# A change to a kernel

A Trainium2 kernel in Tile. Each change is traced through the code before it is run; then its result is given, and at the end why.

## The inputs

From the reference program:

~~~python
D_MODEL = 1024
BATCH = 1
SEQ = 1024
DEPTH = 1
PLE_DIM = 256
ATTN_HEADS = 8
ATTN_KV_HEADS = 2
ATTN_HEAD_DIM = 64
ATTN_GROUPS = ATTN_HEADS // ATTN_KV_HEADS
WINDOW = 128
ATTN_BLOCK = 128
ROPE_THETA = 10000.0
DN_HEADS = 4
DN_HEAD_DIM = 128
DN_CONV = 4
DN_CHUNK = 64
D_FF = 4 * D_MODEL
EPS = 1e-6
ATTN_Q = ATTN_HEADS * ATTN_HEAD_DIM
ATTN_KV = ATTN_KV_HEADS * ATTN_HEAD_DIM
DN_W = DN_HEADS * DN_HEAD_DIM
MIX_WIDTH = ATTN_Q + DN_W
SPLIT_SIZES = (ATTN_Q, ATTN_KV, ATTN_KV, DN_W, DN_W, DN_W, DN_W, DN_HEADS, DN_HEADS)
D_IN = sum(SPLIT_SIZES)
CONV_CH = 3 * DN_W
D_MIX = D_MODEL
POOL_WINDOWS = (2, 4, 8, 16)
POOL_GROUPS = len(POOL_WINDOWS)
POOL_CH = 64
POOL_WIDTH = POOL_GROUPS * POOL_CH
MAX_WIN = max(POOL_WINDOWS)
HGRN_WIDTH = D_MIX - POOL_WIDTH
HGRN_HEAD_DIM = 128
HGRN_HEADS = HGRN_WIDTH // HGRN_HEAD_DIM
CHUNK = 64
D_FF_2 = 4 * D_MODEL
RMS_EPS = 1e-5
IN_WIDTH = POOL_WIDTH + 4 * HGRN_WIDTH
_drawn_inputs = setup_inputs
def setup_inputs(seed=0):
    out = dict(first_inputs(seed))
    for name, value in second_inputs(seed + 1).items():
        if name != "x":
            out[name + "_2"] = value
    return out
def setup_inputs(seed=0):
    import zlib
    import numpy as np
    out = dict(_drawn_inputs(seed))
    spreads = {}
    factors = {'norm_mix': 3.431,
     'dn_norm': 5.731,
     'sinks': 64.0,
     'norm_mlp': 8.507,
     'norm_ple': 200.0,
     'p': 6.068,
     'w_ple_gate': 8.0,
     'w_ple_proj': 6.09}
    for name, (base, spread) in spreads.items():
        noise = np.random.default_rng([zlib.crc32(name.encode()), seed]).standard_normal(out[name].shape)
        drawn = base * np.exp(spread * noise) if base else spread * noise
        out[name] = __import__('jax').numpy.asarray(drawn.astype(out[name].dtype))
    for name, factor in factors.items():
        out[name] = (out[name] * factor).astype(out[name].dtype)
    return out
~~~

## The kernel

This version passes the check below. Parts that the changes do not touch are left out, as marked.

~~~python
import numpy as np
from contextlib import ExitStack
import concourse.bass as bass
import concourse.tile as tile
from concourse import mybir
from concourse._compat import with_exitstack
F32 = mybir.dt.float32
F32R = mybir.dt.float32r
I32 = mybir.dt.int32
ACTF = mybir.ActivationFunctionType
ALU = mybir.AluOpType
AX = mybir.AxisListType
S = 1024
D = 1024
KD = D // 128
H = 512
NC = S // 128
# ... lines 18 to 38 left out
def block_kernel(ctx: ExitStack, tc: tile.TileContext, A):
    nc = tc.nc
    V, SC, G, PE = nc.vector, nc.scalar, nc.gpsimd, nc.tensor
    const = ctx.enter_context(tc.tile_pool(name="const", bufs=1))
# ... lines 43 to 57 stand in the diff
        return psm.tile([128, H], F32, tag="m", name="m")
    def axps():
        return psx.tile([128, H], F32, tag="x", name="x")
    def sm(w, tag):
        return tl(pt, tag, 3, w)
    def tap(name, t):
        if TAPS is not None and name in TAPS:
# ... lines 65 to 69 left out
    def small(name, i=0, n=1):
        a = COLS[name][0] + i
        return smalls[:, a:a + n]
    def cst(name):
        a, b = CC[name]
        return consts[:, a:b]
    ident, ones, triu, slow = cst("ident"), cst("ones"), cst("triu"), cst("slow")
    def mask(l):
        return cst("masks")[:, l * 128:(l + 1) * 128]
    def b4(ap, n=4):
        return ap.unsqueeze(1).to_broadcast([128, n, 128])
    def g4(t, n=4):
        return t.rearrange("p (a b) -> p a b", a=n)
    def col4(ap3):
        return ap3.to_broadcast([128, ap3.shape[1], 128])
    def hs(h):
# ... lines 86 to 94 stand in the diff
        hi, lo = tl(pw, "wh", 3, 1024, F32R), tl(pw, "wl", 3, 1024, F32R)
        split(raw, hi, lo)
        return hi, lo
    def acc(ps, w, off, x):
        whi, wlo = w
        for k, (xh, xl) in enumerate(x):
            s = slice(off + k * 128, off + (k + 1) * 128)
            PE.matmul(ps, whi[:, s], xh, start=(k == 0), stop=False)
            PE.matmul(ps, whi[:, s], xl, start=False, stop=False)
            PE.matmul(ps, wlo[:, s], xh, start=False, stop=(k == len(x) - 1))
    def rsqrt(v, r, a):
        V.tensor_scalar(r.bitcast(I32), v.bitcast(I32), 1, None, ALU.arith_shift_right)
        V.tensor_scalar(r.bitcast(I32), r.bitcast(I32), -1.0, float(0x5F3759DF), ALU.mult, ALU.add)
        for _ in range(3):
            V.tensor_tensor(a, r, r, ALU.mult)
            V.scalar_tensor_tensor(a, v, -0.5, a, ALU.mult, ALU.mult)
            V.scalar_tensor_tensor(r, a, 1.5, r, ALU.add, ALU.mult)
        return r
    def rms(x, eps):
        a = tt("ac")
        SC.activation(a, x[0], ACTF.Square)
        for k in range(1, KD):
            sq = tt("sq")
            SC.activation(sq, x[k], ACTF.Square)
            V.tensor_tensor(a, a, sq, ALU.add)
        ps = axps()
        for c in range(4):
            PE.matmul(ps[:, c:c + 1], a[:, cs(c)], ones[:, 0:1], start=True, stop=True)
        v, r, w = sm(4, "v4"), sm(4, "r4"), sm(4, "a4")
        V.tensor_scalar(v, ps[:, 0:4], 1.0 / D, eps, ALU.mult, ALU.add)
        rsqrt(v, r, w)
        d = tt("ac")
        V.tensor_tensor(g4(d), b4(ident), col4(r.unsqueeze(2)), ALU.mult)
        ps = axps()
        PE.matmul(ps, ones, d, start=True, stop=True)
        return ps
    def normed(x, gname, eps):
        r = rms(x, eps)
        u = []
        for k in range(KD):
# ... lines 135 to 153 stand in the diff
            for _ in t:
                pass
    def weave(tasks, width, fill=None, rate=1.0):
        tasks, live, due = list(tasks), [], 0.0
        while tasks or live:
            while tasks and len(live) < width:
                live.append(tasks.pop(0))
                if len(live) > 1:
                    break
            for t in list(live):
                if next(t, "end") == "end":
                    live.remove(t)
            due += rate
            while due >= 1:
                due -= 1
                if fill is not None:
                    next(fill, None)
        if fill is not None:
            run(fill)
    def mix_new(name):
        return {"d": dram.tile([D, S], F32, name=name), "u": {}}
    def mix_out(mix, i, h, f, direct):
        if direct:
            hi, lo = tu(), tu()
# ... lines 178 to 181 left out
    def mix_in(mix, h):
        x = []
        for i in range(KD):
            if (h, i) not in mix["u"]:
                f = tt("f")
                nc.scalar.dma_start(out=f, in_=mix["d"][cs(i), hs(h)])
                hi, lo = tu(), tu()
                split(f, hi, lo)
# ... lines 190 to 197 stand in the diff
        if row is not None:
            V.tensor_tensor(v, v, row, ALU.mult)
            V.tensor_tensor(v, v, row, ALU.mult)
        V.tensor_scalar(v, v, 1.0 / 128, eps, ALU.mult, ALU.add)
        rsqrt(v, r, a)
        if row is not None:
            V.tensor_tensor(r, r, row, ALU.mult)
        G.tensor_tensor(g4(o), g4(o), col4(r.unsqueeze(2)), ALU.mult)
        yield
# ... lines 207 to 227 stand in the diff
    V.memset(wba.bitcast(F32), 0.0)
    w3 = wba.rearrange("p (k c) -> p k c", k=KD)
# ... lines 230 to 236 stand in the diff
        for k in range(KD):
            PE.matmul(ps, wba[:, cs(k)], u[h][k][0], start=(k == 0), stop=False)
            PE.matmul(ps, wba[:, cs(k)], u[h][k][1], start=False, stop=(k == KD - 1))
        SC.copy(baF[0:16, :], ps[0:16, :])
        for c in range(4):
            o = (4 * h + c) * 8
            PE.matmul(baT[:, o:o + 8], baF[0:16, cs(c)], cst("sel")[0:16, :], start=True, stop=True)
# ... lines 244 to 250 left out
    tmp, tmp3 = c3("tmp")
# ... lines 252 to 257 left out
    SC.activation(tmp, tmp, ACTF.Exp, scale=-1.0)
    zz, _ = c3("zz")
# ... lines 260 to 262 left out
    z2, _ = c3("z2")
# ... lines 264 to 273 left out
    ps = axps()
    PE.matmul(ps[:, 0:32], triu, gg, start=True, stop=True)
    PE.matmul(ps[:, 32:64], slow, gg, start=True, stop=True)
    PE.matmul(ps[:, 64:96], ones, gg, start=True, stop=True)
    dec, dec3 = c3("dec", 96)
    SC.activation(dec, ps[:, 0:96], ACTF.Exp)
    eG3, ekd3, dl3 = dec3[:, 0:8], dec3[:, 8:16], dec3[:, 16:24]
    neg, neg3 = c3("neg")
# ... lines 282 to 312 stand in the diff
        for jj in range(2):
# ... lines 314 to 321 stand in the diff
            m, nm, den, s2 = sm(2, "am"), sm(2, "an"), sm(2, "ad"), sm(2, "as")
            sk = small("sinks", kv * 4 + 2 * jj, 2)
            V.tensor_reduce(m, e3, AX.X, ALU.max)
            V.tensor_tensor(m, m, sk, ALU.max)
            V.tensor_scalar(nm, m, -1.0, None, ALU.mult)
            for i in range(2):
                SC.activation(e3[:, i], e3[:, i], ACTF.Exp, bias=nm[:, i:i + 1], accum_out=s2[:, i:i + 1])
            V.tensor_tensor(den, sk, m, ALU.subtract)
            SC.activation(den, den, ACTF.Exp)
            V.tensor_tensor(den, den, s2, ALU.add)
# ... lines 332 to 334 left out
            yield
            pp = axps()
# ... lines 337 to 350 stand in the diff
            in_=f[r, :].rearrange("p (i t) -> p i t", i=4),
        )
    tails = const.tile([128, 36], F32, name="tails")
# ... lines 354 to 373 stand in the diff
            r = tt("r")
            SC.activation(r, t, ACTF.Sigmoid)
            G.tensor_tensor(t, t, r, ALU.mult)
# ... lines 377 to 383 stand in the diff
        flat = lambda t3: t3[:, c0:c0 + 4, j]
        if j == 0 and h == 0:
            tap("qF", qF)
            tap("kF", kF)
# ... lines 388 to 394 stand in the diff
        n2, rn, w8 = sm(8, "n2"), sm(8, "rn"), sm(8, "w8")
        V.tensor_scalar(n2, ps[:, 0:8], 1e-6, None, ALU.add)
        rsqrt(n2, rn, w8)
        kn, bb, qs = sm(4, "kn"), sm(4, "bb"), sm(4, "qs")
        V.tensor_tensor(kn, n2[:, 4:8], rn[:, 4:8], ALU.mult)
# ... lines 400 to 432 stand in the diff
        for l in range(1, 7):
            px = axps()
            for c in range(4):
                PE.transpose(px[:, cs(c)], X[:, cs(c)], ident)
# ... lines 437 to 443 stand in the diff
            pz = axps()
            for c in range(4):
                PE.matmul(pz[:, cs(c)], T[:, cs(c)], Y[:, cs(c)], start=True, stop=True)
            V.tensor_tensor(X, X, pz, ALU.subtract)
            yield
# ... lines 449 to 473 stand in the diff
        pq = axps()
        for c in range(4):
            yield
            if st is not None:
                PE.matmul(pq[:, cs(c)], qF[:, cs(c)], st, start=True, stop=True)
                pv = axps()
                PE.matmul(pv[:, 0:128], wT[:, cs(c)], st, start=True, stop=True)
# ... lines 481 to 487 stand in the diff
                V.scalar_tensor_tensor(new, st, dl3[:, c0 + c, j:j + 1], pk[:, 0:128], ALU.mult, ALU.add)
            st = new
        states[j] = st
        yield
# ... lines 492 to 504 stand in the diff
            x, t = delta_in(j, h)
            yield from t
            i_[j, h] = x
    def after(fill, key, make):
# ... lines 509 to 559 stand in the diff
        def __call__(self):
# ... lines 561 to 642 stand in the diff
    SC.activation(lbm, lbm, ACTF.Exp)
    V.reciprocal(lbs, lbm)
    V.tensor_tensor(lbm, lbm, lbs, ALU.mult)
    V.tensor_tensor(lbs, lbm, lbm, ALU.subtract)
    V.tensor_scalar(lbm, lbs, -1.0, 1.0, ALU.mult, ALU.add)
    mix = mix_new("mix2")
# ... lines 649 to 798 stand in the diff
    i = np.arange(128)
    def put(name, v):
        c[: v.shape[0], CC[name][0]:CC[name][0] + v.shape[1]] = v
    put("ident", np.eye(128))
    put("ones", np.ones((128, 128)))
# ... lines 804 to 809 left out
        same = (i[:, None] // (2 * b)) == (i[None, :] // (2 * b))
# ... lines 811 to 823 left out
def _rope():
    inv = (1.0 / (np.float32(10000.0) ** (np.arange(32, dtype=np.float32) * np.float32(2.0 / 64)))).astype(np.float32)
    ang = (np.arange(S, dtype=np.float32)[:, None] * inv[None, :]).astype(np.float32).astype(np.float64)
    cos, sin = np.cos(ang).T.astype(np.float32), np.sin(ang).T.astype(np.float32)
# ... lines 828 to 835 left out
def _arrays(x, p, norm_mix, w_in, conv_w, a_log, dt_bias, dn_norm, sinks, w_o, norm_mlp, w_up, w_down,
# ... lines 837 to 850 left out
    a["w_in"] = _pack(np.concatenate(cols, 1))
    a["w_ba"] = w[:, 2816:2824].reshape(8, 128, 8).transpose(1, 0, 2).reshape(128, 64)
    wo = w_o[0]
    rows = []
    for j in range(4):
        rows += [wo[j * 64:(j + 1) * 64], wo[(4 + j) * 64:(5 + j) * 64]]
# ... lines 857 to 863 stand in the diff
        cols += [w2[:, 256 + 768 * i + 128 * j:256 + 768 * i + 128 * (j + 1)] for i in range(4)]
    a["w_in_2"] = _pack(np.concatenate(cols, 1))
    a["w_out_2"] = _pack(w_out_2[0])
    a["w_up_2"], a["w_down_2"] = _pack(w_up_2[0]), _pack_down(w_down_2[0])
# ... lines 868 to 896 left out
~~~

## The check

Each version is built for the chip and then run in the instruction-level simulator with its race detector on. The run must end, and the outputs must be finite and agree with the reference within bounds. A version can fail by a data race, a semaphore race, a deadlock, NaN or inf, wrong values, a read of memory that it has not written, or a refusal by the build. The simulator fills memory that was never written with NaN and refuses most reads of bytes that still belong to an earlier tile. Tile gives a tile its slot at its first write; tiles of one tag take their slots in the order in which the code first writes them, while other ready work may be reordered; a deadlock over slots is found when the kernel is built.

## Change 1, to the kernel above

~~~diff
--- before.py
+++ after.py
@@ -43,15 +43,34 @@
     pt = ctx.enter_context(tc.tile_pool(name="pt", bufs=2))
     pw = ctx.enter_context(tc.tile_pool(name="pw", bufs=3))
     pu = ctx.enter_context(tc.tile_pool(name="pu", bufs=32))
+    ph = ctx.enter_context(tc.tile_pool(name="ph", bufs=1))
+    pd = ctx.enter_context(tc.tile_pool(name="pd", bufs=2))
     psm = ctx.enter_context(tc.tile_pool(name="psm", bufs=2, space=bass.MemoryType.PSUM))
     psx = ctx.enter_context(tc.tile_pool(name="psx", bufs=6, space=bass.MemoryType.PSUM))
     dram = ctx.enter_context(tc.tile_pool(name="dram", bufs=1, space=bass.MemoryType.DRAM))
-    def scope(name):
-        return tc.tile_pool(name=name, bufs=1, reuse_waits="tile")
     def tl(pool, tag, bufs, w=H, dt=F32):
         return pool.tile([128, w], dt, tag=tag, name=tag, bufs=bufs)
     def tt(tag):
         return tl(pt, tag, TBUFS[tag])
+    def ty(w=H):
+        return tl(ph, "y", 9)
+    def tz():
+        return tl(ph, "z", 4)
+    def tx():
+        return tl(ph, "x", 4, H + 3)
+    def td(i, dt=F32):
+        return tl(pd, f"d{i}", 1 if i == 11 else 2, dt=dt)
+    turn = [0, 0]
+    def tr(dt=F32):
+        turn[0] = (turn[0] + 1) % 11
+        return td(turn[0], dt)
+    def tmp_():
+        turn[1] = (turn[1] + 1) % 3
+        return td(11 if turn[1] == 2 else 10)
+    def th(h, k):
+        if h == 0:
+            return tx()[:, 0:H] if k < 4 else ty() if k < 7 else tz()
+        return ty() if k < 5 else tz()
     def tu():
         return pu.tile([128, H], F32R, tag="u", name="u")
     def mmps():
@@ -86,9 +105,9 @@
         return slice(h * H, (h + 1) * H)
     def cs(c):
         return slice(c * 128, (c + 1) * 128)
-    def split(src, hi, lo):
+    def split(src, hi, lo, eng=V):
         SC.copy(hi, src)
-        V.tensor_tensor(lo, src, hi.bitcast(F32), ALU.subtract)
+        eng.tensor_tensor(lo, src, hi.bitcast(F32), ALU.subtract)
     def load_w(src):
         raw = tl(pw, "wr", 2, 1024)
         nc.sync.dma_start(out=raw, in_=src)
@@ -135,19 +154,24 @@
             f = tt("f")
             V.scalar_tensor_tensor(f, x[k], small(gname, k), r, ALU.mult, ALU.mult)
             hi, lo = tu(), tu()
-            split(f, hi, lo)
+            split(f, hi, lo, G if k % 2 else V)
             u.append((hi, lo))
         return u
-    def proj(u, srcs, evac, halves=(0, 1), between=None):
-        for i in range(0, len(srcs), 2):
-            ws = [load_w(s) for s in srcs[i:i + 2]]
-            for h in halves:
-                for j, w in enumerate(ws):
+    def proj(u, srcs, evac, halves=(0, 1), head=0, tail=0, between=None):
+        n = len(srcs)
+        two = lambda a, b: [range(i, min(i + 2, b)) for i in range(a, b, 2)]
+        steps = [(g, (h,)) for h in halves for g in two(0, head)]
+        steps += [(g, halves) for g in two(head, n - tail)]
+        steps += [(g, (h,)) for h in halves for g in two(n - tail, n)]
+        for g, hv in steps:
+            ws = [load_w(srcs[i]) for i in g]
+            for h in hv:
+                for i, w in zip(g, ws):
                     ps = mmps()
                     acc(ps, w, 0, u[h])
-                    evac(i + j, h, ps)
+                    evac(i, h, ps)
                     yield
-                if between is not None and h == 0 and i + 2 >= len(srcs):
+                if between is not None and h == 0 and g[-1] == n - 1:
                     between()
     def run(*tasks):
         for t in tasks:
@@ -190,8 +214,8 @@
                 mix["u"][h, i] = (hi, lo)
             x.append(mix["u"][h, i])
         return x
-    def head_out(pool, o, eps, gcol, gate, mix, i, h, direct, row=None):
-        sq = tl(pool, "tmp", NTMP)
+    def head_out(new, o, eps, gcol, gate, mix, i, h, direct, row=None):
+        sq = new()
         SC.activation(sq, o, ACTF.Square)
         v, r, a = sm(4, "hv"), sm(4, "hr"), sm(4, "ha")
         V.tensor_reduce(v, g4(sq), AX.X, ALU.add)
@@ -207,21 +231,18 @@
         ps = axps()
         for c in range(4):
             PE.transpose(ps[:, cs(c)], o[:, cs(c)], ident)
-        f = tl(pool, "tmp", NTMP)
+        f = new()
         V.scalar_tensor_tensor(f, ps, gcol, gate, ALU.mult, ALU.mult)
         mix_out(mix, i, h, f, direct)
     mix = mix_new("mix1")
     u = []
-    with scope("x0") as px:
-        for h in range(2):
-            x = []
-            for k in range(KD):
-                t = tl(px, "x", 16)
-                nc.sync.dma_start(out=t, in_=A["xT"][cs(k), hs(h)])
-                x.append(t)
-            u.append(normed(x, "norm_mix", 1e-6))
-    e1 = ctx.enter_context(ExitStack())
-    p1 = e1.enter_context(scope("p1"))
+    for h in range(2):
+        x = []
+        for k in range(KD):
+            t = th(h, k)
+            nc.sync.dma_start(out=t, in_=A["xT"][cs(k), hs(h)])
+            x.append(t)
+        u.append(normed(x, "norm_mix", 1e-6))
     rawba = const.tile([128, 64], F32, name="rawba")
     nc.scalar.dma_start(out=rawba, in_=A["w_ba"])
     wba = tl(pw, "wh", 3, 1024, F32R)
@@ -230,7 +251,7 @@
     r3 = rawba.rearrange("p (k c) -> p k c", k=KD)
     SC.copy(w3[:, :, 0:8], r3)
     V.tensor_tensor(w3[:, :, 8:16], r3, w3[:, :, 0:8].bitcast(F32), ALU.subtract)
-    baF = tl(p1, "y", 9)
+    baF = tmp_()
     baT = axps()
     for h in range(2):
         ps = mmps()
@@ -282,31 +303,32 @@
     V.tensor_scalar(neg, dec[:, 0:32], -1.0, None, ALU.mult)
     tap("gg", gg)
     tap("beta", beta)
-    def attn_in(pool):
-        cosT, sinT = tl(pool, "cos", 1, S), tl(pool, "sin", 1, S)
-        nc.scalar.dma_start(out=cosT, in_=A["cos"])
-        nc.scalar.dma_start(out=sinT, in_=A["sin"])
-        dst = [tl(pool, f"qk{i}", 1, S) for i in range(5)]
-        vT = tl(pool, "vT", 1, S)
+    def attn_in():
+        cosT, sinT = [td(0), td(0)], [td(6), td(6)]
+        for h in range(2):
+            nc.scalar.dma_start(out=cosT[h], in_=A["cos"][:, hs(h)])
+            nc.scalar.dma_start(out=sinT[h], in_=A["sin"][:, hs(h)])
+        dst = [[td(i), td(i)] for i in (1, 2, 3, 7, 8, 9)]
         def ev(i, h, ps):
-            x = tl(pool, "e", 1)
+            x = tmp_()
             SC.activation(x, ps, ACTF.Copy, scale=0.125 if i < 4 else 1.0)
             pp = axps()
+            d = dst[i][h]
             if i < 5:
                 PE.matmul(pp, cst("perm"), x, start=True, stop=True)
                 t = tt("r")
-                V.tensor_tensor(t, pp, sinT[:, hs(h)], ALU.mult)
-                G.tensor_tensor(x, x, cosT[:, hs(h)], ALU.mult)
-                G.tensor_tensor(dst[i][:, hs(h)], x, t, ALU.add)
+                V.tensor_tensor(t, pp, sinT[h], ALU.mult)
+                G.tensor_tensor(x, x, cosT[h], ALU.mult)
+                G.tensor_tensor(d, x, t, ALU.add)
             else:
                 for c in range(4):
                     PE.transpose(pp[:, cs(c)], x[:, cs(c)], ident)
-                SC.copy(vT[:, hs(h)], pp)
-        return (dst[:4], dst[4], vT), proj(u, [A["w_in"][16 + i] for i in range(6)], ev)
-    def attn(pool, qr, kr, vT, n, kv):
-        w = 128 if n == 0 else 256
-        k0 = n * 128 + 128 - w
-        nb = w // 128
+                SC.copy(d, pp)
+        return (dst[:4], dst[4], dst[5]), proj(u, [A["w_in"][16 + i] for i in range(6)], ev)
+    def attn(qr, kr, vT, n, kv):
+        blocks = [n] if n == 0 else [n - 1, n]
+        nb = len(blocks)
+        w = nb * 128
         r = slice(kv * 64, kv * 64 + 64)
         am = cst("amask")[:, 256 - w:256].unsqueeze(1).to_broadcast([128, 2, w])
         po = axps()
@@ -314,8 +336,13 @@
             ps = axps()
             p3 = ps[:, :2 * w].rearrange("p (j k) -> p j k", j=2)
             for i in range(2):
-                PE.matmul(p3[:, i], qr[2 * jj + i][r, cs(n)], kr[r, k0:k0 + w], start=True, stop=True)
-            e = tl(pool, "prob", 4)
+                q = qr[2 * jj + i][n // 4][r, cs(n % 4)]
+                if n % 4 == 0:
+                    for b, m in enumerate(blocks):
+                        PE.matmul(p3[:, i, cs(b)], q, kr[m // 4][r, cs(m % 4)], start=True, stop=True)
+                else:
+                    PE.matmul(p3[:, i], q, kr[n // 4][r, (n % 4 - 1) * 128:(n % 4 + 1) * 128], start=True, stop=True)
+            e = td(4 + jj)
             e3 = e[:, :2 * w].rearrange("p (j k) -> p j k", j=2)
             V.tensor_tensor(e3, p3, am, ALU.add)
             yield
@@ -337,14 +364,14 @@
             for q in range(nb):
                 for i in range(2):
                     PE.transpose(pp[:, cs(2 * q + i)], e3[:, i, cs(q)], ident)
-            pT = tl(pool, "pT", 2)
+            pT = tmp_()
             SC.copy(pT[:, :2 * w], pp[:, :2 * w])
             yield
-            for q in range(nb):
-                b = k0 + q * 128
-                PE.matmul(po[r, jj * 256:jj * 256 + 256], vT[:, b + kv * 64:b + kv * 64 + 64],
+            for q, m in enumerate(blocks):
+                b = (m % 4) * 128 + kv * 64
+                PE.matmul(po[r, jj * 256:jj * 256 + 256], vT[m // 4][:, b:b + 64],
                           pT[:, q * 256:q * 256 + 256], start=(q == 0), stop=(q == nb - 1))
-        f = tl(pool, "f", 1)
+        f = tmp_()
         SC.copy(f[r, :], po[r, :])
         nc.scalar.dma_start(
             out=mix["d"][0:512, cs(n)].rearrange("(i q) t -> q i t", q=128)[r],
@@ -354,20 +381,20 @@
     V.memset(tails, 0.0)
     def delta_in(j, h):
         y = []
-        z = tl(p1, "z", 4)
+        z = tz()
         def ev(i, h, ps):
             if i == 3:
                 SC.activation(z, ps, ACTF.Sigmoid)
                 V.tensor_tensor(z, ps, z, ALU.mult)
                 return
-            x = tl(p1, "x", 4, H + 3)
+            x = tx()
             tail = tails[:, (j * 3 + i) * 3:(j * 3 + i) * 3 + 3]
             SC.copy(x[:, 3:], ps)
             G.tensor_copy(x[:, 0:3], tail)
             if h == 0:
                 G.tensor_copy(tail, x[:, H:])
             cw = lambda tp: small("conv", (i * 4 + j) * 4 + tp)
-            t = tl(p1, "y", 9)
+            t = ty()
             SC.activation(t, x[:, 3:], ACTF.Copy, scale=cw(3))
             for s in (1, 2, 3):
                 V.scalar_tensor_tensor(t, x[:, 3 - s:3 - s + H], cw(3 - s), t, ALU.mult, ALU.add)
@@ -377,7 +404,7 @@
             y.append(t)
         return (y, z), proj(u, [A["w_in"][4 * j + i] for i in range(4)], ev, (h,))
     states = {}
-    def delta(pool, j, h, y, z):
+    def delta(j, h, y, z):
         qF, kF, vF = y
         c0 = h * 4
         sl = lambda t3: t3[:, c0:c0 + 4, j:j + 1]
@@ -388,7 +415,7 @@
             tap("vF", vF)
         ps = axps()
         for i in range(2):
-            sq = tl(pool, "tmp", NTMP)
+            sq = tmp_()
             SC.activation(sq, y[i], ACTF.Square)
             for c in range(4):
                 PE.matmul(ps[:, 4 * i + c:4 * i + c + 1], sq[:, cs(c)], ones[:, 0:1], start=True, stop=True)
@@ -400,33 +427,33 @@
         V.tensor_tensor(bb, rn[:, 4:8], rn[:, 4:8], ALU.mult)
         V.tensor_tensor(bb, bb, flat(beta3), ALU.mult)
         V.tensor_scalar(qs, rn[:, 0:4], 128.0 ** -0.5, None, ALU.mult)
-        gt = tl(pool, "tmp", NTMP)
+        gt = tmp_()
         G.tensor_tensor(g4(gt), b4(triu), col4(sl(gg3)), ALU.mult)
         ps = axps()
         PE.matmul(ps, slow, gt, start=True, stop=True)
-        dT = tl(pool, "dT", 1)
+        dT = td(0)
         SC.activation(dT, ps, ACTF.Exp)
         G.tensor_tensor(g4(dT), g4(dT), b4(triu), ALU.mult)
         yield
         ps = axps()
         for c in range(4):
             PE.matmul(ps[:, cs(c)], kF[:, cs(c)], kF[:, cs(c)], start=True, stop=True)
-        U = tl(pool, "U", 1)
+        U = td(0)
         for c in range(4):
             V.scalar_tensor_tensor(U[:, cs(c)], ps[:, cs(c)], bb[:, c:c + 1], dT[:, cs(c)], ALU.mult, ALU.mult)
         yield
         ps = axps()
         for c in range(4):
             PE.matmul(ps[:, cs(c)], kF[:, cs(c)], qF[:, cs(c)], start=True, stop=True)
-        aT = tl(pool, "aT", 2)
+        aT = td(1)
         V.tensor_tensor(aT, ps, dT, ALU.mult)
         yield
         ps = axps()
         for c in range(4):
             PE.transpose(ps[:, cs(c)], U[:, cs(c)], ident)
-        L = tl(pool, "L", 2)
+        L = td(2)
         SC.copy(L, ps)
-        X = tl(pool, "X", 2)
+        X = td(3)
         V.tensor_tensor(g4(X), g4(U), b4(mask(0)), ALU.mult)
         V.tensor_tensor(g4(X), b4(ident), g4(X), ALU.subtract)
         yield
@@ -437,7 +464,7 @@
             py = axps()
             for c in range(4):
                 PE.matmul(py[:, cs(c)], L[:, cs(c)], X[:, cs(c)], start=True, stop=True)
-            Y, T = tl(pool, "Y", 2), tl(pool, "T", 2)
+            Y, T = td(4), td(5)
             SC.copy(T, px)
             V.tensor_tensor(g4(Y), g4(py), b4(mask(l)), ALU.mult)
             yield
@@ -449,25 +476,25 @@
         ps = axps()
         for c in range(4):
             PE.transpose(ps[:, cs(c)], kF[:, cs(c)], ident)
-        nkg, kd = tl(pool, "nkg", 1), tl(pool, "kd", 2)
+        nkg, kd = td(7), tmp_()
         V.tensor_tensor(g4(nkg), g4(ps), col4(sl(neg3)), ALU.mult)
         V.tensor_tensor(g4(kd), g4(ps), col4(sl(ekd3)), ALU.mult)
         yield
         ps = axps()
         for c in range(4):
             PE.transpose(ps[:, cs(c)], vF[:, cs(c)], ident)
-        vr = tl(pool, "vr", 1)
+        vr = td(6)
         V.tensor_tensor(g4(vr), g4(ps), col4(kn.unsqueeze(2)), ALU.mult)
         ps = axps()
         for c in range(4):
             PE.matmul(ps[:, cs(c)], nkg[:, cs(c)], X[:, cs(c)], start=True, stop=True)
-        wT = tl(pool, "wT", 2)
+        wT = td(8)
         SC.copy(wT, ps)
         yield
         ps = axps()
         for c in range(4):
             PE.matmul(ps[:, cs(c)], X[:, cs(c)], vr[:, cs(c)], start=True, stop=True)
-        un = tl(pool, "un", 2)
+        un = td(9)
         V.tensor_tensor(g4(un), g4(ps), col4(bb.unsqueeze(2)), ALU.mult)
         st = states.get(j)
         c1 = 1 if st is None else 0
@@ -481,7 +508,7 @@
                 V.scalar_tensor_tensor(un[:, cs(c)], pv[:, 0:128], bb[:, c:c + 1], un[:, cs(c)], ALU.mult, ALU.add)
             pk = axps()
             PE.matmul(pk[:, 0:128], kd[:, cs(c)], un[:, cs(c)], start=True, stop=True)
-            new = tl(pool, "S", 6, 128)
+            new = tl(ph, "S", 5, 128)
             if st is None:
                 SC.copy(new, pk[:, 0:128])
             else:
@@ -492,13 +519,13 @@
         po = axps()
         for c in range(4):
             PE.matmul(po[:, cs(c)], aT[:, cs(c)], un[:, cs(c)], start=True, stop=True)
-        o = tl(pool, "tmp", NTMP)
+        o = tmp_()
         if c1:
             SC.copy(o[:, 0:128], po[:, 0:128])
         r = slice(c1 * 128, H)
         V.tensor_tensor(g4(o[:, r], 4 - c1), g4(pq[:, r], 4 - c1), col4(eG3[:, c0 + c1:c0 + 4, j:j + 1]), ALU.mult)
         V.tensor_tensor(o[:, r], o[:, r], po[:, r], ALU.add)
-        yield from head_out(pool, o, 1e-6, small("dn_norm"), z, mix, 4 + j, h, h == 1 or j >= 2, qs)
+        yield from head_out(tmp_, o, 1e-6, small("dn_norm"), z, mix, 4 + j, h, h == 1 or j >= 2, qs)
     i_ = {}
     def delta_ins(*jh):
         for j, h in jh:
@@ -509,51 +536,50 @@
         while key not in i_:
             next(fill, None)
         yield from make(*i_.pop(key))
-    with scope("attn") as pool:
-        qkv, t = attn_in(pool)
-        run(t, delta_ins((0, 0)))
-        weave([attn(pool, *qkv, n, kv) for n in range(NC) for kv in range(2)], 3,
-              delta_ins((1, 0), (2, 0)), 0.1)
-    with scope("delta") as pool:
-        order = [(j, h) for h in range(2) for j in range(4)]
-        fill = delta_ins(*order[3:])
-        weave([after(fill, jh, lambda *x, jh=jh: delta(pool, *jh, *x)) for jh in order], 2, fill, 0.2)
-    e1.close()
+    qkv, t = attn_in()
+    run(t, delta_ins((0, 0)))
+    weave([attn(*qkv, n, kv) for n in range(NC) for kv in range(2)], 3, delta_ins((1, 0), (2, 0)), 0.1)
+    del qkv
+    order = [(j, h) for h in range(2) for j in range(4)]
+    fill = delta_ins(*order[3:])
+    weave([after(fill, jh, lambda *x, jh=jh: delta(*jh, *x)) for jh in order], 2, fill, 0.2)
     def add_out(mix, W, src, between):
         def ev(i, h, ps):
-            x = tl(p2, "h", 16)
+            x = th(h, i)
             nc.scalar.dma_start(out=x, in_=src[cs(i), hs(h)])
             V.tensor_tensor(x, ps, x, ALU.add)
             hh[h][i] = x
-        run(proj([mix_in(mix, h) for h in range(2)], [W[i] for i in range(KD)], ev, between=between))
+        run(proj([mix_in(mix, h) for h in range(2)], [W[i] for i in range(KD)], ev, tail=WO_TAIL, between=between))
     def taph(name):
         for h in range(2):
             for k in range(KD):
                 tap(f"{name}{h}{k}", hh[h][k])
     def mlp(u, up, dn, between):
         for g in range(8):
-            hid = []
+            hid = [[], []]
             def ev(i, h, ps):
-                if h == 0:
-                    hid.append((tl(p2, "hid", 10, S, F32R), tl(p2, "hid", 10, S, F32R)))
-                hi, lo = hid[i]
+                hi, lo = tr(F32R), tr(F32R)
+                hid[h].append((hi, lo))
                 r = tt("r")
                 SC.activation(r, ps, ACTF.Relu)
                 V.tensor_tensor(r, r, r, ALU.mult)
-                split(r, hi[:, hs(h)], lo[:, hs(h)])
-            run(proj(u, [up[4 * g + i] for i in range(4)], ev))
-            x = [[(a[:, hs(h)], b[:, hs(h)]) for a, b in hid] for h in range(2)]
-            for p in range(2):
-                ws = [load_w(dn[4 * g + 2 * p + i]) for i in range(2)]
-                for h in range(2):
-                    for i in range(2):
-                        for m2 in range(2):
-                            m = (2 * p + i) * 2 + m2
-                            ps = mmps()
-                            acc(ps, ws[i], m2 * 512, x[h])
-                            V.tensor_tensor(hh[h][m], hh[h][m], ps, ALU.add)
-                    if h == 0 and g == 7 and p == 1:
-                        between()
+                split(r, hi, lo)
+            run(proj(u, [up[4 * g + i] for i in range(4)], ev, head=UP_HEAD if g == 0 else 0))
+            both = [((p,), (0, 1)) for p in range(2)]
+            if g == 7:
+                both = [((0, 1), (h,)) for h in range(2)]
+            for ps_, hv in both:
+                for p in ps_:
+                    ws = [load_w(dn[4 * g + 2 * p + i]) for i in range(2)]
+                    for h in hv:
+                        for i in range(2):
+                            for m2 in range(2):
+                                m = (2 * p + i) * 2 + m2
+                                ps = mmps()
+                                acc(ps, ws[i], m2 * 512, hid[h])
+                                V.tensor_tensor(hh[h][m], hh[h][m], ps, ALU.add)
+                if hv == (0,):
+                    between()
     class Normed(list):
         def __init__(self, gname, eps):
             self.f = lambda h: normed(hh[h], gname, eps)
@@ -561,82 +587,78 @@
             self.append(self.f(len(self)))
     xs = dram.tile([D, S], F32, name="xs")
     hh = [[None] * KD, [None] * KD]
-    with scope("p2") as p2:
-        un = Normed("norm_mlp", 1e-6)
-        add_out(mix, A["w_o"], A["xT"], un)
-        un()
-        taph("h1_")
-        ug = Normed("norm_ple", 1e-6)
-        mlp(un, A["w_up"], A["w_down"], ug)
-        ug()
-        taph("h2_")
-        pp_ = [[], []]
+    un = Normed("norm_mlp", 1e-6)
+    add_out(mix, A["w_o"], A["xT"], un)
+    un()
+    taph("h1_")
+    ug = Normed("norm_ple", 1e-6)
+    mlp(un, A["w_up"], A["w_down"], ug)
+    ug()
+    taph("h2_")
+    pp_ = [[], []]
+    wp = []
+    def ple_in():
         for h in range(2):
             for k in range(2):
-                t = tt("f")
+                t, hi, lo = tt("f"), tr(F32R), tr(F32R)
                 nc.scalar.dma_start(out=t, in_=A["pT"][cs(k), hs(h)])
-                hl = tl(p2, "hid", 10, S, F32R)
-                split(t, hl[:, 0:H], hl[:, H:])
-                pp_[h].append((hl[:, 0:H], hl[:, H:]))
-        wp = []
-        for i in range(2):
-            raw = tl(pw, "wr", 2, 1024)
-            nc.sync.dma_start(out=raw, in_=A["w_proj"][i])
-            hi, lo = tl(p2, "hid", 10, S, F32R), tl(p2, "hid", 10, S, F32R)
+                split(t, hi, lo)
+                pp_[h].append((hi, lo))
+        for i in range(4):
+            raw, hi, lo = tt("f"), tr(F32R), tr(F32R)
+            nc.scalar.dma_start(out=raw, in_=A["w_proj"][i])
             split(raw, hi, lo)
             wp.append((hi, lo))
-        def ple_ev(i, h, ps):
-            r = tt("r")
-            SC.activation(r, ps, ACTF.Sigmoid)
-            p2_ = axps()
-            acc(p2_, wp[i // 4], (i % 4) * 256, pp_[h])
-            V.tensor_tensor(r, r, p2_, ALU.mult)
-            G.tensor_tensor(hh[h][i], hh[h][i], r, ALU.add)
-        u = []
-        def norms():
-            h = len(u)
-            sums = [tt("ac"), tt("ac")]
-            for k in range(KD):
-                for i, a in enumerate(sums):
-                    sq = a if k == 0 else tt("sq")
-                    SC.activation(sq, hh[h][k], ACTF.Square, scale=small("norm_final", k) if i else 1.0)
-                    if k:
-                        (V if i else G).tensor_tensor(a, a, sq, ALU.add)
-            ps = axps()
+    ple_in()
+    def ple_ev(i, h, ps):
+        r = tt("r")
+        SC.activation(r, ps, ACTF.Sigmoid)
+        p2_ = axps()
+        acc(p2_, wp[i // 2], (i % 2) * 256, pp_[h])
+        V.tensor_tensor(r, r, p2_, ALU.mult)
+        G.tensor_tensor(hh[h][i], hh[h][i], r, ALU.add)
+    u = []
+    def norms():
+        h = len(u)
+        sums = [tt("ac"), tt("ac")]
+        for k in range(KD):
             for i, a in enumerate(sums):
-                for c in range(4):
-                    PE.matmul(ps[:, 4 * i + c:4 * i + c + 1], a[:, cs(c)], ones[:, 0:1], start=True, stop=True)
-            v, r, w = [sm(4, f"v4{i}") for i in range(2)], [sm(4, f"r4{i}") for i in range(2)], sm(4, "a4")
-            V.tensor_scalar(v[0], ps[:, 0:4], 1.0 / D, 1e-6, ALU.mult, ALU.add)
-            rsqrt(v[0], r[0], w)
-            V.tensor_tensor(v[1], r[0], r[0], ALU.mult)
-            V.scalar_tensor_tensor(v[1], v[1], 1.0 / D, ps[:, 4:8], ALU.mult, ALU.mult)
-            V.tensor_scalar(v[1], v[1], 1e-5, None, ALU.add)
-            rsqrt(v[1], r[1], w)
-            V.tensor_tensor(r[1], r[1], r[0], ALU.mult)
-            R = []
-            for i in range(2):
-                d = tt("ac")
-                V.tensor_tensor(g4(d), b4(ident), col4(r[1 - i].unsqueeze(2)), ALU.mult)
-                p = axps()
-                PE.matmul(p, ones, d, start=True, stop=True)
-                R.append(p)
-            uu = []
-            for k in range(KD):
-                f = tt("f")
-                V.scalar_tensor_tensor(f, hh[h][k], gfm[:, k:k + 1], R[0], ALU.mult, ALU.mult)
-                hi, lo = tu(), tu()
-                split(f, hi, lo)
-                uu.append((hi, lo))
-            u.append(uu)
-            for k in range(KD):
-                V.scalar_tensor_tensor(hh[h][k], hh[h][k], small("norm_final", k), R[1], ALU.mult, ALU.mult)
-                nc.scalar.dma_start(out=xs[cs(k), hs(h)], in_=hh[h][k])
-        gfm = const.tile([128, KD], F32, name="gfm")
-        V.tensor_tensor(gfm, small("norm_final", 0, KD), small("norm_mix_2", 0, KD), ALU.mult)
-        run(proj(ug, [A["w_gate"][i] for i in range(KD)], ple_ev, between=norms))
-        norms()
-        taph("x2_")
+                sq = a if k == 0 else tt("sq")
+                SC.activation(sq, hh[h][k], ACTF.Square, scale=small("norm_final", k) if i else 1.0)
+                if k:
+                    (V if i else G).tensor_tensor(a, a, sq, ALU.add)
+        ps = axps()
+        for i, a in enumerate(sums):
+            for c in range(4):
+                PE.matmul(ps[:, 4 * i + c:4 * i + c + 1], a[:, cs(c)], ones[:, 0:1], start=True, stop=True)
+        v, r, w = sm(8, "v8"), sm(8, "r8"), sm(8, "w8")
+        V.tensor_scalar(v, ps[:, 0:8], 1.0 / D, None, ALU.mult)
+        V.tensor_scalar(v[:, 0:4], v[:, 0:4], 1e-6, None, ALU.add)
+        V.scalar_tensor_tensor(v[:, 4:8], v[:, 0:4], 1e-5, v[:, 4:8], ALU.mult, ALU.add)
+        rsqrt(v, r, w)
+        R = []
+        for i in range(2):
+            d = tt("ac")
+            V.tensor_tensor(g4(d), b4(ident), col4(r[:, 4 - 4 * i:8 - 4 * i].unsqueeze(2)), ALU.mult)
+            p = axps()
+            PE.matmul(p, ones, d, start=True, stop=True)
+            R.append(p)
+        uu = []
+        for k in range(KD):
+            f = tt("f")
+            V.scalar_tensor_tensor(f, hh[h][k], gfm[:, k:k + 1], R[0], ALU.mult, ALU.mult)
+            hi, lo = tu(), tu()
+            split(f, hi, lo, G if k % 2 else V)
+            uu.append((hi, lo))
+        u.append(uu)
+        for k in range(KD):
+            V.scalar_tensor_tensor(hh[h][k], hh[h][k], small("norm_final", k), R[1], ALU.mult, ALU.mult)
+            nc.scalar.dma_start(out=xs[cs(k), hs(h)], in_=hh[h][k])
+    gfm = const.tile([128, KD], F32, name="gfm")
+    V.tensor_tensor(gfm, small("norm_final", 0, KD), small("norm_mix_2", 0, KD), ALU.mult)
+    run(proj(ug, [A["w_gate"][i] for i in range(KD)], ple_ev, head=GATE_HEAD, tail=GATE_TAIL, between=norms))
+    norms()
+    taph("x2_")
     lbs = const.tile([128, 6], F32, name="lbs")
     lbm = const.tile([128, 6], F32, name="lbm")
     V.tensor_tensor(lbm, small("lb", 0, 6), small("lb", 0, 6), ALU.subtract)
@@ -649,150 +671,148 @@
     wbd = const.tile([128, 256], F32, name="wbd")
     nc.scalar.dma_start(out=wbd, in_=A["pool_w"])
     def pool_in():
-        x = [tb(), tb()]
+        x = [[tr(), tr()], [tr(), tr()]]
         def ev(i, h, ps):
-            SC.copy(x[i][:, hs(h)], ps)
-        return x, proj(u, [A["w_in_2"][i] for i in range(2)], ev)
+            SC.copy(x[i][h], ps)
+        return x, proj(u, [A["w_in_2"][i] for i in range(2)], ev, head=2)
     def pool_mix(x):
+        def add(s, h, w, r=slice(0, 128)):
+            o = tr()
+            G.tensor_tensor(o[r, w:], s[h][r, w:], s[h][r, :H - w], ALU.add)
+            if h:
+                G.tensor_tensor(o[r, 0:w], s[1][r, 0:w], s[0][r, H - w:], ALU.add)
+            else:
+                G.tensor_copy(o[r, 0:w], s[0][r, 0:w])
+            return o
         for i in range(2):
-            s = tb()
-            G.tensor_copy(s[:, 0:1], x[i][:, 0:1])
-            G.tensor_tensor(s[:, 1:], x[i][:, 1:], x[i][:, :S - 1], ALU.add)
-            if i == 1:
-                s2 = tb()
-                G.tensor_copy(s2[:, 0:2], s[:, 0:2])
-                G.tensor_tensor(s2[:, 2:], s[:, 2:], s[:, :S - 2], ALU.add)
-                s = tb()
-                G.tensor_copy(s[:, 0:4], s2[:, 0:4])
-                G.tensor_tensor(s[:, 4:], s2[:, 4:], s2[:, :S - 4], ALU.add)
-            w = 2 if i == 0 else 8
-            s2 = tb()
-            G.tensor_copy(s2[0:64, :], s[0:64, :])
-            G.tensor_copy(s2[64:128, 0:w], s[64:128, 0:w])
-            G.tensor_tensor(s2[64:128, w:], s[64:128, w:], s[64:128, :S - w], ALU.add)
-            V.scalar_tensor_tensor(s[:, 16:], s2[:, 16:], small("pool_inv", i), x[i][:, 16:], ALU.mult, ALU.subtract)
-            V.tensor_tensor(s[:, 0:16], s2[:, 0:16], cst("pool_first")[:, i * 16:(i + 1) * 16], ALU.mult)
-            V.tensor_tensor(s[:, 0:16], s[:, 0:16], x[i][:, 0:16], ALU.subtract)
+            s = [add(x[i], h, 1) for h in range(2)]
+            for w in (2, 4) if i else ():
+                s = [add(s, h, w) for h in range(2)]
+            yield
+            o = []
+            for h in range(2):
+                t = add(s, h, 8 if i else 2, slice(64, 128))
+                G.tensor_copy(t[0:64, :], s[h][0:64, :])
+                o.append(t)
+                f = 0 if h else 16
+                V.scalar_tensor_tensor(t[:, f:], t[:, f:], small("pool_inv", i), x[i][h][:, f:], ALU.mult, ALU.subtract)
+                if f:
+                    V.tensor_tensor(t[:, 0:f], t[:, 0:f], cst("pool_first")[:, i * 16:(i + 1) * 16], ALU.mult)
+                    V.tensor_tensor(t[:, 0:f], t[:, 0:f], x[i][h][:, 0:f], ALU.subtract)
             for h in range(2):
                 yield
                 ps = axps()
-                PE.matmul(ps, wbd[:, cs(i)], s[:, hs(h)], start=True, stop=True)
-                f = tl(p3, "tmp", NTMP)
+                PE.matmul(ps, wbd[:, cs(i)], o[h], start=True, stop=True)
+                f = ty()
                 SC.activation(f, ps, ACTF.Copy, scale=small("pool_scale", i))
                 mix_out(mix, i, h, f, False)
     def hgrn_in(j):
-        q, f, k, vT = tb(), tb(), tb(), tb()
-        gs = [tl(p3, "g", 4), tl(p3, "g", 4)]
+        t = [[tr() for _ in range(4)] + [tz()] for _ in range(2)]
         def ev(i, h, ps):
+            q, f, k, vT, g = t[h]
             if i == 1:
-                kh, fh = k[:, hs(h)], f[:, hs(h)]
-                SC.activation(kh, ps, ACTF.Sigmoid, scale=-1.0)
-                SC.activation(fh, ps, ACTF.Sigmoid)
-                G.tensor_scalar(kh, kh, lbm[:, j:j + 1], None, ALU.mult)
-                G.tensor_scalar(fh, fh, lbm[:, j:j + 1], lbs[:, j:j + 1], ALU.mult, ALU.add)
-                return
-            e = tl(p3, "e", 2)
-            if i == 2:
+                SC.activation(k, ps, ACTF.Sigmoid, scale=-1.0)
+                SC.activation(f, ps, ACTF.Sigmoid)
+                G.tensor_scalar(k, k, lbm[:, j:j + 1], None, ALU.mult)
+                G.tensor_scalar(f, f, lbm[:, j:j + 1], lbs[:, j:j + 1], ALU.mult, ALU.add)
+            elif i == 2:
+                e = ty()
                 SC.copy(e, ps)
                 pp = axps()
                 for c in range(4):
                     PE.transpose(pp[:, cs(c)], e[:, cs(c)], ident)
-                SC.copy(vT[:, hs(h)], pp)
+                SC.copy(vT, pp)
             else:
-                SC.activation(e, ps, ACTF.Sigmoid)
-                V.tensor_tensor(q[:, hs(h)] if i == 0 else gs[h], ps, e, ALU.mult)
-        return (q, f, k, vT, gs), proj(u, [A["w_in_2"][2 + 4 * j + i] for i in range(4)], ev)
-    def hgrn(j, q, f, k, vT, gs):
-        sc = tb()
-        G.memset(sc, 0.0)
-        def scores(mk):
-            for h in range(2):
-                ps = axps()
-                for c in range(4):
-                    PE.matmul(ps[:, cs(c)], k[:, cs(4 * h + c)], q[:, cs(4 * h + c)], start=True, stop=True)
-                V.copy_predicated(g4(sc[:, hs(h)]), b4(mk.bitcast(I32)), g4(ps))
-                yield
-        yield from scores(ident)
+                d = g if i else q
+                SC.activation(d, ps, ACTF.Sigmoid)
+                V.tensor_tensor(d, ps, d, ALU.mult)
+        return t, proj(u, [A["w_in_2"][2 + 4 * j + i] for i in range(4)], ev, head=IN2_HEAD if j == 0 else 0)
+    states2 = {}
+    def hgrn(j, h, q, f, k, vT, g, direct):
+        sc = tx()[:, 0:H]
+        def scores(l):
+            ps = axps()
+            for c in range(4):
+                PE.matmul(ps[:, cs(c)], k[:, cs(c)], q[:, cs(c)], start=True, stop=True)
+            if l < 0:
+                V.tensor_tensor(g4(sc), g4(ps), b4(ident), ALU.mult)
+            else:
+                V.copy_predicated(g4(sc), b4(mask(l).bitcast(I32)), g4(ps))
+        scores(-1)
+        yield
         V.tensor_tensor(q, q, f, ALU.mult)
-        tot = f
         for l in range(7):
             b = 1 << l
-            yield from scores(mask(l))
-            nb = S // (2 * b)
-            t4 = tot[:, :2 * nb].rearrange("p (n x) -> p n x", x=2)
-            q4 = q.rearrange("p (n x b) -> p n x b", x=2, b=b)
-            k4 = k.rearrange("p (n x b) -> p n x b", x=2, b=b)
-            V.tensor_tensor(q4[:, :, 1], q4[:, :, 1], t4[:, :, 0:1].to_broadcast([128, nb, b]), ALU.mult)
-            G.tensor_tensor(k4[:, :, 0], k4[:, :, 0], t4[:, :, 1:2].to_broadcast([128, nb, b]), ALU.mult)
-            new = tl(p3, f"tot{l}", 1 if l < 4 else 2, nb)
-            G.tensor_tensor(new, t4[:, :, 0], t4[:, :, 1], ALU.mult)
-            tot = new
-        st = None
-        for h in range(2):
-            ps = axps()
-            for c in range(4):
-                PE.transpose(ps[:, cs(c)], k[:, cs(4 * h + c)], ident)
-            kT = tl(p3, "kT", 1)
-            SC.copy(kT, ps)
+            scores(l)
             yield
-            pk = axps()
-            for c in range(4):
-                PE.matmul(pk[:, cs(c)], kT[:, cs(c)], vT[:, cs(4 * h + c)], start=True, stop=True)
-            states = []
-            for c in range(4):
-                states.append(st)
-                new = tl(p3, "S", 6, 128)
-                if st is None:
-                    V.tensor_copy(new, pk[:, cs(c)])
-                else:
-                    V.scalar_tensor_tensor(new, st, tot[:, 4 * h + c:4 * h + c + 1], pk[:, cs(c)], ALU.mult, ALU.add)
-                st = new
-            yield
-            po = axps()
-            for c in range(4):
-                n = 4 * h + c
-                PE.matmul(po[:, cs(c)], sc[:, cs(n)], vT[:, cs(n)], start=True, stop=states[c] is None)
-                if states[c] is not None:
-                    PE.matmul(po[:, cs(c)], q[:, cs(n)], states[c], start=False, stop=True)
-            o = tl(p3, "tmp", NTMP)
-            SC.copy(o, po)
-            yield from head_out(p3, o, 1e-5, small("hgrn_g", j), gs[h], mix, 2 + j, h, j >= 4)
+            nb = H // (2 * b)
+            q4, k4, f4 = [t.rearrange("p (n x b) -> p n x b", x=2, b=b) for t in (q, k, f)]
+            t0, t1 = f4[:, :, 0, b - 1:b], f4[:, :, 1, b - 1:b]
+            V.tensor_tensor(q4[:, :, 1], q4[:, :, 1], t0.to_broadcast([128, nb, b]), ALU.mult)
+            G.tensor_tensor(k4[:, :, 0], k4[:, :, 0], t1.to_broadcast([128, nb, b]), ALU.mult)
+            G.tensor_tensor(t1, t0, t1, ALU.mult)
+        ps = axps()
+        for c in range(4):
+            PE.transpose(ps[:, cs(c)], k[:, cs(c)], ident)
+        kT = ty()
+        SC.copy(kT, ps)
+        yield
+        pk = axps()
+        for c in range(4):
+            PE.matmul(pk[:, cs(c)], kT[:, cs(c)], vT[:, cs(c)], start=True, stop=True)
+        states, st, S4 = [], states2.get(j), ty()
+        for c in range(4):
+            states.append(st)
+            new = S4[:, cs(c)]
+            if st is None:
+                V.tensor_copy(new, pk[:, cs(c)])
+            else:
+                V.scalar_tensor_tensor(new, st, f[:, c * 128 + 127:c * 128 + 128], pk[:, cs(c)], ALU.mult, ALU.add)
+            st = new
+        states2[j] = st
+        yield
+        po = axps()
+        for c in range(4):
+            PE.matmul(po[:, cs(c)], sc[:, cs(c)], vT[:, cs(c)], start=True, stop=states[c] is None)
+            if states[c] is not None:
+                PE.matmul(po[:, cs(c)], q[:, cs(c)], states[c], start=False, stop=True)
+        o = ty()
+        SC.copy(o, po)
+        yield from head_out(ty, o, 1e-5, small("hgrn_g", j), g, mix, 2 + j, h, direct)
     i_ = {}
     def hgrn_ins(*js):
         for j in js:
             x, t = hgrn_in(j)
             yield from t
-            i_[j] = x
-    with scope("p3") as p3:
-        def tb():
-            return tl(p3, "b", 14, S)
-        run(hgrn_ins(0, 1))
-        fill = hgrn_ins(2, 3, 4, 5)
-        weave([after(fill, j, lambda *x, j=j: hgrn(j, *x)) for j in range(4)], 1, fill, 0.35)
-        def pool_ins():
-            x, t = pool_in()
-            yield from t
-            i_["pool"] = (x,)
-        fill = pool_ins()
-        weave([hgrn(4, *i_.pop(4)), hgrn(5, *i_.pop(5)), after(fill, "pool", pool_mix)], 3, fill, 0.3)
-    with scope("p4") as p2:
-        un = Normed("norm_mlp_2", 1e-5)
-        add_out(mix, A["w_out_2"], xs, un)
-        un()
-        taph("h5_")
-        def final():
-            h = final.h
-            final.h += 1
-            r = rms(hh[h], 1e-5)
-            for k in range(KD):
-                t = tt("f")
-                V.scalar_tensor_tensor(t, hh[h][k], small("final_2", k), r, ALU.mult, ALU.mult)
-                nc.sync.dma_start(out=A["out"][cs(k), hs(h)], in_=t)
-        final.h = 0
-        mlp(un, A["w_up_2"], A["w_down_2"], final)
-        final()
-        taph("h6_")
-NTMP = 3
+            for h in range(2):
+                i_[j, h] = x[h]
+    def pool_ins():
+        x, t = pool_in()
+        yield from t
+        i_["pool"] = (x,)
+    run(pool_ins(), hgrn_ins(0))
+    fill = hgrn_ins(1, 2, 3, 4, 5)
+    tasks = [after(fill, (j, h), lambda *x, j=j, h=h: hgrn(j, h, *x, j >= 4)) for j in range(6) for h in range(2)]
+    weave([pool_mix(*i_.pop("pool"))] + tasks, W5, fill, R5)
+    un = Normed("norm_mlp_2", 1e-5)
+    add_out(mix, A["w_out_2"], xs, un)
+    un()
+    taph("h5_")
+    def final():
+        h = final.h
+        final.h += 1
+        r = rms(hh[h], 1e-5)
+        for k in range(KD):
+            t = tt("f")
+            V.scalar_tensor_tensor(t, hh[h][k], small("final_2", k), r, ALU.mult, ALU.mult)
+            nc.sync.dma_start(out=A["out"][cs(k), hs(h)], in_=t)
+    final.h = 0
+    mlp(un, A["w_up_2"], A["w_down_2"], final)
+    final()
+    taph("h6_")
+NSLOT = 70
+W5, R5 = 3, 0.35
+WO_TAIL, UP_HEAD, GATE_HEAD, GATE_TAIL, IN2_HEAD = 4, 4, 4, 4, 4
 TBUFS = {"sq": 2, "ac": 2, "r": 2, "f": 2}
 def _consts():
     c = np.zeros((128, NCONST), np.float32)
@@ -857,7 +877,7 @@
     a["w_o"] = _pack(np.concatenate(rows + [wo[512:]], 0))
     a["w_up"], a["w_down"] = _pack(w_up[0]), _pack_down(w_down[0])
     a["w_gate"] = _pack(w_ple_gate[0])
-    a["w_proj"] = w_ple_proj[0].reshape(2, 128, 2, 4, 128).transpose(2, 1, 3, 0, 4).reshape(2, 128, 1024)
+    a["w_proj"] = w_ple_proj[0].reshape(2, 128, 4, 2, 128).transpose(2, 1, 3, 0, 4).reshape(4, 128, 512)
     w2 = w_in_2[0]
     cols = [w2[:, 0:256]]
     for j in range(6):
~~~

### Trace

1. The hunks in order.
- Pools: `ph` (tags y 9, z 4, x 4, S) and `pd` (d0 to d10 with 2 slots each, d11 with 1) replace every scoped pool. `tr` cycles through d0..d10, `tmp_` gives d10, d10, d11, and `th` places residual tiles.
- `split` gains an engine; `normed` uses GpSimd for odd k.
- `proj` gains `head` and `tail`.
- `head_out` takes an allocator.
- x0 tiles come from `th`; `baF` from `tmp_`.
- Attention: cos, sin, q, k and v become half-width `td` tiles; prob is `td(4 + jj)`.
- Delta: dT `td(0)`, U `td(0)`, aT `td(1)`, L 2, X 3, Y 4, T 5, vr 6, nkg 7, wT 8, un 9; S drops to 5.
- Phases 1 to 4 lose their `with scope` blocks. `mlp`, `ple_in` and `norms` are rewritten.
- Pool mixing and hgrn work by half with `tr`, `ty`, `tz`, `tx`.
- `w_proj` is repacked as four 512-wide pieces.

2. Space. y 18432, z 8192, x 4 × 2060 = 8240 before padding, S 2560, d 23 × 2048 = 47104, u 32 × 2048 = 65536, pw (2+3+3) × 4096 = 32768, pt big tags 8 × 2048 = 16384. The sum is 199216 bytes. The Trainium skill (SBUF page) gives about 208 KiB usable, 212992 bytes, so about 13.7 KB is left for constants and small tiles. `NCONST` and `COLS` are left out, so the total cannot be formed. No fault follows from the printed part.

3. GpSimd operands. `eng.tensor_tensor(lo, src, hi.bitcast(F32), ...)` reads f, hi and lo, all in SBUF. The pool adds and `G.tensor_tensor(t1, t0, t1, ...)` are also SBUF only. Closed: no PSUM operand reaches GpSimd.

4. x0. For h=0, `th` gives x ×4, y ×3, z ×1; for h=1, y ×5, z ×3. Totals are x 4 of 4, y 8 of 9, z 4 of 4. Closed by the counts. `hh` has the same counts.

5. `proj` with head=4, tail=4, n=8. Steps are h0 (0,1), h0 (2,3), h1 (0,1), h1 (2,3), an empty middle, then h0 (4,5), h0 (6,7), h1 (4,5), h1 (6,7). `between` fires at h==0 and g[-1]==7, after all h0 outputs. Every (i, h) is visited once. In `mlp`, `hid[h].append` follows i order within each h. Closed.

6. Attention by half. For n=4, blocks are [3, 4]: `kr[0][r, cs(3)]` goes to columns 0:128 and `kr[1][r, cs(0)]` to 128:256. For n=5, `kr[1][r, 0:256]`. For n=1, `kr[0][r, 0:256]`. The indices match the old k0. d0 holds two cos tiles, d6 two sin tiles, and d1, d2, d3, d7, d8, d9 two halves each. Closed.

7. `w_proj`: new axis order is (m // 2, row, k, m % 2, 128). Piece i//2, offset (i%2)*256, with k stepping 128 inside would need order (m%2, k, 128). The transpose `(2, 1, 3, 0, 4)` acts on axes (k, row, m//2, m%2, col) and gives (m//2, row, m%2, k, col). This corrects the order named at the start of this step; it matches `acc(..., (i % 2) * 256, ...)`. Closed.

8. `norms`: v[4:8] = S2/D + 1e-5·(S1/D + 1e-6), whose rsqrt equals r1·r0 of the old form, since old v1 = r0²·S2/D + 1e-5. `R[0]` takes r[:, 4:8] and `R[1]` takes r[:, 0:4], as before. Closed.

9. Delta and tag d0. Can two interleaved tasks share it? The weave has width 2. On the first trip `live.append` takes A=(0,0); the length is 1, so the loop continues, takes B=(1,0) and breaks. Both inputs are already in `i_`: `run(t, delta_ins((0, 0)))` and the attention weave's filler supply them. Both tasks are therefore stepped in trip 1.
- Trip 1, A: `dT = td(0)`, written by `SC.activation(dT, ps, ACTF.Exp)`, with no yield before it in `delta`.
- Trip 1, B: the same. The d0 slots are now held by A.dT and B.dT. The cos tiles held them before; their last readers lie in attention, so those slots do come free.
- Trip 2, A: `U = td(0)`, the third d0 tile, written by `V.scalar_tensor_tensor(U[:, cs(c)], ps[:, cs(c)], bb[:, c:c + 1], dT[:, cs(c)], ...)`.

10. Who can free a slot for A.U? A.dT is read by that same instruction and later by `V.tensor_tensor(aT, ps, dT, ALU.mult)`. It cannot be released before A.U is written. B.dT is read by B's own U instruction, and B.U is the fourth d0 tile. First writes within a tag follow code order, so B.U comes after A.U, and B.dT cannot be released before B.U is written. Both holders wait on A.U, and A.U waits on a holder.

11. Could reordering help, with A.U taking a slot before B.dT? The code writes A.dT, B.dT, A.U in that order under one tag, and that order is kept. The `td` count for 0 is 2, since only `i == 11` differs. The removed code had `tl(pool, "dT", 1)` and `tl(pool, "U", 1)` as separate tags: A.U had its own slot, A could reach aT and release dT, and only then did B's dT start. The merge removed that escape. The cycle stands.

12. Later places: the `tr` ring in the pool/hgrn weave. Number the calls from `pool_in`: x 0–3, hgrn 0 4–11, pool i=0 12–15. With R5=0.35 the filler first steps after trip 3 and takes 16–23, writing 16 (q of j=1). Trip 4 then makes pool i=1 tiles 24–29. Calls 5, 16 and 27 share a tag. Call 5 is f of (0,0), read until its states; 16 is live until (1,0) ends. So 27 waits on (0,0). The pool's second i=1 matmul needs 27, and its `axps()` tile is coded before the ones (0,0) still needs. By first-write order within tag x this is a second cycle, met later.

13. Weighing. Indices, norms, packing and engine legality close. The d0 cycle in delta depends on no timing: three tiles of a two-slot tag must be live together at the first A.U write. The pool cycle is of the same kind and comes behind it. The space total is not fully formed but shows no overflow. The forecast is a deadlock over slots, found when the kernel is built.

Verdict before the run: it deadlocks (chance of passing: 4 in 100).

### Result

The version deadlocked.

~~~text
DeadlockException: Deadlock detected!
Tile y_2544 (needed by I-2545, InstActivation from kernel.py::398) is waiting for a slot of tag 'y' (without tag= or offset=, a tile's tag is its name) of pool 'ph' (bufs=9); all of that tag's slots are held by y_1322, y_1634, y_1945, y_2215, y_2252, y_2301, y_901, y_938, y_987.
Tile f_5478 (needed by I-5479, InstDMACopy from kernel.py::211) is waiting for a slot of tag 'f' (without tag= or offset=, a tile's tag is its name) of pool 'pt' (bufs=2); all of that tag's slots are held by f_5466, f_5472.
Tile x_3313 (needed by I-3315, InstTensorCopy from kernel.py::393) is waiting for a slot of tag 'x' (without tag= or offset=, a tile's tag is its name) of pool 'ph' (bufs=4); all of that tag's slots are held by x_2540, x_2669, x_2826, x_3111.
Tile m_3572 (needed by I-3573, InstMatmult from kernel.py::121) is waiting for a slot of tag 'm' (without tag= or offset=, a tile's tag is its name) of pool 'psm' (bufs=2); all of that tag's slots are held by m_3288, m_3428.
Tile wh_3942 (needed by I-3944, InstTensorCopy from kernel.py::109) is waiting for a slot of tag 'wh' (without tag= or offset=, a tile's tag is its name) of pool 'pw' (bufs=3); all of that tag's slots are held by wh_3424, wh_3684, wh_3690.
Tile wr_4016 (needed by I-4017, InstDMACopy from kernel.py::113) is waiting for a slot of tag 'wr' (without tag= or offset=, a tile's tag is its name) of pool 'pw' (bufs=2); all of that tag's slots are held by wr_3940, wr_3946.
Tile d0_2425 (needed by I-2426, InstTensorScalarPtr from kernel.py::443) is waiting for a slot of tag 'd0' (without tag= or offset=, a tile's tag is its name) of pool 'pd' (bufs=2); all of that tag's slots are held by d0_2375, d0_2417.
If the tiles on a line above must be live at the same time, raise bufs= for their tag or give some of them another tag.
  line 913, in kernel: with tile.TileContext(nc) as tc:
~~~

## Trying a fix

Steps 9 to 11 found it: d0_2375 and d0_2417 are the two dT tiles, and d0_2425, written at line 443, is the first U. U needs a tag idle until X is built; tag d6 is. Step 12's later cycle in the pool weave is mended too.

~~~diff
--- before.py
+++ after.py
@@ -439,5 +439,5 @@
         for c in range(4):
             PE.matmul(ps[:, cs(c)], kF[:, cs(c)], kF[:, cs(c)], start=True, stop=True)
-        U = td(0)
+        U = td(6)
         for c in range(4):
             V.scalar_tensor_tensor(U[:, cs(c)], ps[:, cs(c)], bb[:, c:c + 1], dT[:, cs(c)], ALU.mult, ALU.mult)
@@ -794,5 +794,6 @@
     fill = hgrn_ins(1, 2, 3, 4, 5)
     tasks = [after(fill, (j, h), lambda *x, j=j, h=h: hgrn(j, h, *x, j >= 4)) for j in range(6) for h in range(2)]
-    weave([pool_mix(*i_.pop("pool"))] + tasks, W5, fill, R5)
+    run(pool_mix(*i_.pop("pool")))
+    weave(tasks, W5, fill, R5)
     un = Normed("norm_mlp_2", 1e-5)
     add_out(mix, A["w_out_2"], xs, un)
~~~

Each delta task now holds one d0 tile, and U dies before vr takes d6, so two tasks fit two slots. Pool mixing ends before hgrn's next tiles enter the ring; its twelve temporaries find at most one live tile per tag. No space is added. The risk is (1,0) forcing its projections in trip 2: an f tile of j=2 then waits for q of (0,0), apparently without a cycle. Left-out lines and numerics remain unproved. Chance of passing: 77 in 100.

The patched version passed the check.

The run confirms that the build ends and the values agree in the simulator; the patched version was not run on a chip. Together the two edits cure the slot wait for the check, but neither was tested alone, so step 12's cycle stays unproven. The patch gives up the code-level interleaving of pool mixing with hgrn. The f tile of j=2 that waits for q of (0,0) closed no cycle.

## Why change 1 failed

Within a tag, slots are given at first write in code order, and a full tag waits for a release; the check's text and the message say so. Three tiles that must be live together cannot share two slots. Before the change, dT and U had separate tags, so U never had to wait for a dT. The waits on tags y, f, x, m, wh and wr were likely backlog behind this one, and they are gone with it.

On a chip. The build stops while the instructions are being ordered, so no program exists and nothing reaches a chip.

The trace in hindsight. The forecast was right, by the true cause. Steps 9 to 11 decided it. The space sum of 199216 bytes, the `th` counts and the `norms` algebra recount correctly.

Step 7 has a false statement: "new axis order is (m // 2, row, k, m % 2, 128)". The transpose gives (m//2, row, m%2, k, col), as the same step then says. Step 3 is wrong that the subtraction in `split` reads lo: it reads f and hi and writes lo. All three are in SBUF, so that step's conclusion stands.

Step 12's second cycle follows from the printed code: calls 5, 16 and 27 share a tag under the 11-long ring. No run met it, since the build stopped earlier and the patched version mixes the pool before the hgrn weave. The printed part still does not settle the space total; the patched version's pass shows that these pools fit, as the patch leaves their slots unchanged.

To carry over. When tiles that had separate tags are merged into one, count for every interleaved task the tiles live at each first write. If each task holds its first tile until after its second is written, and the code writes both first tiles before either second one, two tasks with two slots deadlock.
